# A change to a kernel

A Trainium2 kernel in raw Bass. Each change is traced through the code before it is run; then its result is given, and at the end why.

## The inputs

From the reference program:

~~~python
D_MODEL = 1024
BATCH = 1
SEQ = 256
DEPTH = 2
CHUNK = 64
N_A_LAYERS = DEPTH // 2
N_B_LAYERS = DEPTH - N_A_LAYERS
SSM_EXPAND = 2
D_INNER = SSM_EXPAND * D_MODEL
SSM_HEAD_DIM = 64
SSM_HEADS = D_INNER // SSM_HEAD_DIM
SSM_GROUPS = 8
SSM_HEADS_PER_GROUP = SSM_HEADS // SSM_GROUPS
D_STATE = 128
D_CONV = 4
CONV_DIM = D_INNER + 2 * SSM_GROUPS * D_STATE
D_IN_PROJ = 2 * D_INNER + 2 * SSM_GROUPS * D_STATE + SSM_HEADS
DT_MIN = 1e-3
DT_MAX = 1e-1
SB_HEADS = 16
SB_HEAD_DIM = D_MODEL // SB_HEADS
SB_WIDTH = SB_HEADS * SB_HEAD_DIM
Q_BLOCK = 128
D_FF = 4 * D_MODEL
DEEPNORM_ALPHA = (2 * DEPTH) ** 0.25
DEEPNORM_BETA = (8 * DEPTH) ** -0.25
LN_EPS = 1e-5
RMS_EPS = 1e-5
DEPTH_2 = 1
H_A = 8
HD_A = 64
W_A = H_A * HD_A
MOBA_BLOCK = 256
MOBA_TOPK = 3
Q_CHUNK = 64
NUM_BUCKETS = 32
MAX_EXACT = NUM_BUCKETS // 2
MAX_DISTANCE = 128
H_B = 4
HD_B = 128
W_B = H_B * HD_B
CONV_K = 4
DN_CHUNK = 64
N_GROUPS = 4
EXPERTS_PER_GROUP = 8
TOPK_IN_GROUP = 2
D_FF_EXPERT = 256
def setup_inputs(seed=0):
    out = dict(first_inputs(seed))
    for name, value in second_inputs(seed + 1).items():
        if name != "x":
            out[name + "_2"] = value
    return out
def setup_inputs(seed=0):
    import zlib
    import numpy as np
    out = dict(_drawn_inputs(seed))
    spreads = {}
    factors = {'ssm_conv_b': 3.473,
     'rel_bias_2': 3.225,
     'final_norm_w_2': 7.716,
     'norm1_w_2': 8.0,
     'norm2_w_2': 5.204,
     'b_mod_2': 3.135,
     'onorm_w_2': 8.0,
     'b_rg_2': 8.0,
     'b_re_2': 45.626}
    for name, (base, spread) in spreads.items():
        noise = np.random.default_rng([zlib.crc32(name.encode()), seed]).standard_normal(out[name].shape)
        drawn = base * np.exp(spread * noise) if base else spread * noise
        out[name] = jnp.asarray(drawn.astype(out[name].dtype))
    for name, factor in factors.items():
        out[name] = (out[name] * factor).astype(out[name].dtype)
    return out
~~~

## The kernel

This version passes the check below. Parts that the changes do not touch are left out, as marked.

~~~python
from contextlib import ExitStack
import concourse.bass as bass
from concourse import mybir
F32 = mybir.dt.float32
F32R = mybir.dt.float32r
ACT = mybir.ActivationFunctionType
ALU = mybir.AluOpType
AX_X = mybir.AxisListType.X
P = 128
T = 256
TT = T // P
D = 1024
KD = D // P
# ... lines 14 to 93 left out
def gate_up_at(e, half):
    return at("moe", gate_up_index(e, half))
def down_at(e):
    return at("moe", down_index(e))
RAW_FROM = gate_up_at(0, 1) + 1
# ... lines 99 to 113 left out
DENSE = (4, 3)
# ... lines 115 to 135 left out
def build(nc, x, weights, small, consts, levels, onehot, cols, rows, ln_rows, rms_rows, b_mod, rel_bias, out):
    with ExitStack() as ctx:
# ... lines 138 to 142 left out
        PS = ctx.enter_context(nc.psum_tensor("banks", [P, 8, 512], F32))
# ... lines 144 to 149 left out
        hTh = mem("hT_hi", 104, [P, KD, T], F32R)
        hTl = mem("hT_lo", 112, [P, KD, T], F32R)
# ... lines 152 to 162 left out
        before = const[:, slice(*CONST["before"])]
# ... lines 164 to 176 left out
        small_raw = mem("w_small", 188, [P, KD * SMALL_W])
        small_hi = mem("w_small_hi", 203, [P, KD * SMALL_W], F32R)
        small_lo = mem("w_small_lo", 205.375, [P, KD * SMALL_W], F32R)
        wsh = small_hi[:, :].rearrange("p (k n) -> p k n", k=KD)
        wsl = small_lo[:, :].rearrange("p (k n) -> p k n", k=KD)
# ... lines 182 to 274 left out
        hgT = [mem("group_T0", 104, [P, KD, 8 * SLOTS]), mem("group_T1", 136, [P, KD, 8 * SLOTS])]
# ... lines 276 to 294 left out
        S = Signals()
# ... lines 296 to 301 left out
        def bank(n, m=1):
# ... lines 303 to 339 left out
        def _(act):
# ... lines 341 to 744 left out
            act.wait_ge(S["unit_done"], gate_up_at(0, 1) + 1)
            for t in range(TT):
                A(gbuf[0][:, 256 * t:256 * t + 256], PS[:, DENSE[t], 0:256], ACT.Silu).then_inc(S["g_silu"], 1)
# ... lines 748 to 750 left out
            def sparse():
                for n in range(0, KD, 2):
# ... lines 753 to 778 left out
            def every():
# ... lines 780 to 786 left out
                for e in range(EXPERTS):
                    if e:
                        for half in range(2):
                            split_m(gate_up_at(e, half))
                        act.wait_ge(S["unit_done"], gate_up_at(e, 1) + 1)
# ... lines 792 to 816 left out
        def _(pe):
            mm = pe.matmul
            def product(out, a, b, start, stop):
                mm(out, a[0], b[0], start=start, stop=False)
                mm(out, a[0], b[1], start=False, stop=False)
                return mm(out, a[1], b[0], start=False, stop=stop)
            def split_unit(u, ks):
                pe.wait_ge(S["w_lo_done"], u + 1)
                v = u - RAW_FROM
                parts = (hi[u % RING], lo[u % RING]) if v < 0 else (hi_m[v % 2], lo_m[v % RAW_RING])
                return [t[:, :].rearrange("p (k f) -> p k f", k=ks) for t in parts]
            def half_T(u, c, xT, out):
                if u == 0 and c == 0:
                    w = [t[0][:, :].rearrange("p (k f) -> p k f", k=KD) for t in (hi, lo)]
                else:
                    w = split_unit(u, KD)
                for k in range(KD):
                    if u == 0 and c == 0 and k % 2 == 0:
                        pe.wait_ge(*(S["w_lo_done"], 1) if k == 6 else (S["first_lo"], k // 2 + 1))
                    last = product(out, [t[:, k, c * P:(c + 1) * P] for t in w], [f(k) for f in xT], k == 0,
                                   k == KD - 1)
# ... lines 838 to 841 left out
            def tile_N(u, t, xT, k0, ks, outs, start, stop, middle=None, ready=None):
                w = split_unit(u, ks)
                for c in range(4 // ks):
                    for k in range(ks):
                        if ready:
                            ready(k0 + k)
                        last = product(outs[c][t], [f(k0 + k)[:, t * P:(t + 1) * P] for f in xT],
# ... lines 849 to 871 left out
            def to_T(r, source, ready, banks=4):
# ... lines 873 to 881 left out
                pe.wait_ge(S["tr_lo"], 4 * r + 4)
# ... lines 883 to 887 left out
            hT = tiles(hTh, hTl)
# ... lines 889 to 891 left out
            def small_tile(out, t, c0, n):
                for k in range(KD):
                    last = product(out, [f(k)[:, t * P:(t + 1) * P] for f in hT],
                                   [s[:, k, c0:c0 + n] for s in (wsh, wsl)], k == 0, k == KD - 1)
                return last
            def small_rows(b, c0, n):
                for k in range(KD):
                    last = product(PS[0:n, b, 0:T], [s[:, k, c0:c0 + n] for s in (wsh, wsl)], [f(k) for f in hT],
                                   k == 0, k == KD - 1)
# ... lines 901 to 906 left out
            def in_unit(n):
                unit_T(at("in", n), hT, [PS[:, n % 4, c * T:(c + 1) * T] for c in range(2)])
            def z_half(n, c):
                if c == 0:
                    pe.wait_ge(*(S["conv_done"], 14) if n == 0 else (S["z_done"], max(n - 1, 1)))
                last = half_T(at("in", 16 + n), c, hT, PS[:, (1, 7)[n % 2], c * T:(c + 1) * T])
# ... lines 913 to 1008 left out
            out_tile(1, 1).then_inc(S["unit_done"], 1)
            out_tile(5, 0)
            group_sums(GROUPS - 1)
            out_tile(5, 1).then_inc(S["unit_done"], 1)
# ... lines 1013 to 1016 left out
            out_tile(3, 1).then_inc(S["unit_done"], 1)
            out_tile(7, 1, lambda last: to_T_half(0, 0, h, 0, 0)).then_inc(S["unit_done"], 1)
# ... lines 1019 to 1022 left out
            def mlp(m, r, between, last_middle):
                outs = [[PS[:, 4 + 2 * c + t, :] for t in range(TT)] for c in range(2)]
                def up_tile(e, t, middle=None):
                    w = split_unit(up_at(m, e), KD)
                    for k in range(KD):
                        if k % 4 == 0:
                            pe.wait_ge(S["tr_lo"], 4 * r + 2 * t + k // 4 + 1)
                        last = product(PS[:, t, T * e:T * e + T], [f(k)[:, t * P:(t + 1) * P] for f in hT],
                                       [s[:, k, :] for s in w], k == 0, k == KD - 1)
# ... lines 1032 to 1039 left out
                def up(e):
                    pe.wait_ge(*(S["act_lo"], CHUNKS * m + e - 3) if e in (4, 5) else
                               (S["relu_done"], CHUNKS * m + (2 if e == 3 else e - 3)))
                    unit_T(up_at(m, e), hT, [PS[:, (e + 2) % 4, c * T:(c + 1) * T] for c in range(2)])
# ... lines 1044 to 1056 left out
                up_tile(0, 1).then_inc(S["unit_done"], 1)
# ... lines 1058 to 1061 left out
                half_T(up_at(m, 2), 0, hT, PS[:, 0, 0:T])
                rows_to_T(1)
                half_T(up_at(m, 2), 1, hT, PS[:, 0, T:2 * T]).then_inc(S["unit_done"], 1)
# ... lines 1065 to 1071 left out
                down_tile(CHUNKS - 2, 1).then_inc(S["unit_done"], 1)
                down_tile(CHUNKS - 1, 1, last_middle).then_inc(S["unit_done"], 1)
# ... lines 1074 to 1077 left out
            def v_tile(n, t):
                pe.wait_ge(S["tr_lo"], 8 + 2 * t + n % 2 + 1)
                return tile_N(at("v", n), t, hT, 4 * (n % 2), 4, [[PS[:, 4 + 2 * (n // 2) + c, :] for c in range(TT)]],
# ... lines 1081 to 1090 left out
                v_tile(n, 1).then_inc(S["unit_done"], 1)
            def kq_unit(i, bank):
                unit_T(kq_at(i), hT, [PS[:, bank, c * T:(c + 1) * T] for c in range(2)])
# ... lines 1094 to 1131 left out
            v_tile(2, 1).then_inc(S["unit_done"], 1)
            sb_scores(1)
            v_tile(3, 0)
            v_tile(3, 1).then_inc(S["unit_done"], 1)
# ... lines 1136 to 1150 left out
                    o_tile(0, 1).then_inc(S["unit_done"], 1)
# ... lines 1152 to 1158 left out
            o_tile(2, 1).then_inc(S["unit_done"], 1)
# ... lines 1160 to 1162 left out
            o_tile(1, 1).then_inc(S["unit_done"], 1)
            o_tile(3, 1, lambda last: to_T_half(0, 0, h, 8, 0)).then_inc(S["unit_done"], 1)
# ... lines 1165 to 1172 left out
            def va_zb_tile(n, t):
                pe.wait_ge(S["tr_lo"], 16 + 2 * t + n % 2 + 1)
                return tile_N(at(("va", "zb")[n // 2], n % 2), t, hT, 4 * (n % 2), 4,
# ... lines 1176 to 1188 left out
                va_zb_tile(n, 1).then_inc(S["unit_done"], 1)
            va_zb_tile(3, 0)
            va_zb_tile(3, 1).then_inc(S["unit_done"], 1)
# ... lines 1192 to 1194 left out
            for n in range(4):
                unit_T(at(("qa", "ka")[n // 2], n % 2), hT, [PS[:, n, c * T:(c + 1) * T] for c in range(2)])
# ... lines 1197 to 1199 left out
            def conv2_half(i):
# ... lines 1201 to 1203 left out
                last = half_T(at("conv2", n), c, hT, PS[:, 6 + n % 2, c * T:(c + 1) * T])
                if c == 1:
                    last.then_inc(S["unit_done"], 1)
            def gate_tile(n, t):
# ... lines 1208 to 1212 left out
                last = tile_N(at("gate", n), t, hT, 4 * (n % 2), 4, [[PS[:, 6 + b, :] for b in range(TT)]], n % 2 == 0,
# ... lines 1214 to 1318 left out
                    if m >= 2:
                        wait(pe, S["xt_copied"], 2 * (m - 2) + t - 1)
                        for n in range(H_B):
                            last = pe.transpose(tr_bank(0, 4 + t)[:, n, :], Xi[:, 4 * t + n, :], ident)
                        last.then_inc(S["xt_tr"], 1)
                for t in range(TT):
                    pe.wait_ge(S["u_read"], 2 * m + t - 1)
                    wait(pe, S["xt_copied"], 2 * (m - 1) + t - 1)
                    if m < 6:
                        four(2 + t, t, lambda n: XiT[:, n, :], lambda n: Ub[:, n, :]).then_inc(S["v_mm"], 1)
                    else:
                        four(4 + t, t, lambda n: Ub[:, n, :], lambda n: XiT[:, n, :]).then_inc(S["v_mm"], 1)
            pe.wait_ge(S["x_upd"], 14)
            four(2, 0, lambda n: XiT[:, n, :], lambda n: R[:, n, :]).then_inc(S["vn_mm"], 1)
            gate_tile(4, 0)
            pe.wait_ge(S["vn_sb"], 1)
            four(3, 0, lambda n: kd[:, n, :], lambda n: vn0[:, n, :]).then_inc(S["vn_mm"], 1)
            gate_tile(4, 1)
            pe.wait_ge(S["vn_sb"], 2)
            four(0, 0, lambda n: tile(4 + n, 1), lambda n: S1[:, n, :]).then_inc(S["ks_mm"], 1)
            four(1, 0, lambda n: tile(n, 1), lambda n: S1[:, n, :]).then_inc(S["ks_mm"], 1)
            four(4, 0, lambda n: PT[:, n, :], lambda n: vn0[:, n, :]).then_inc(S["o_mm"], 1)
            gate_tile(5, 0)
            pe.wait_ge(S["r1_done"], 1)
            four(2, 1, lambda n: XiT[:, n, :], lambda n: R[:, n - 4, :]).then_inc(S["vn_mm"], 1)
            gate_tile(5, 1)
            pe.wait_ge(S["vn_sb"], 3)
            four(5, 1, lambda n: PT[:, n, :], lambda n: R[:, n - 4, :]).then_inc(S["o_mm"], 1)
            for n in (6, 7):
                for t in range(TT):
                    gate_tile(n, t)
            pe.wait_ge(S["o_step"], 2)
            for t in range(TT):
                for n in range(H_B):
                    last = pe.transpose(tr_bank(0, 4 + t)[:, n, :], ob[:, t, n * P:(n + 1) * P], ident)
                last.then_inc(S["delta_tr"], 1)
            for n in range(2):
                unit_N(at("up_a", n), tiles(yaTh, yaTl), 0, 4, [[PS[:, 2 * n + t, :] for t in range(TT)]], True, True)
            pe.wait_ge(S["yb_lo"], 2)
            pe.wait_ge(S["gate_read"], 8)
            def up_b_tile(n, t):
                return tile_N(at("up_b", n), t, tiles(ybTh, ybTl), 0, 4, [[PS[:, 4 + 2 * n + b, :] for b in range(TT)]],
                              True, True)
            up_b_tile(0, 0)
            up_b_tile(1, 0).then_inc(S["tile_done"], 1)
            up_b_tile(0, 1).then_inc(S["unit_done"], 1)
            to_T_tile(5, 0, mm_a, 20, 0)
            up_b_tile(1, 1).then_inc(S["unit_done"], 1)
            def wout2_tile(n, t):
                pe.wait_ge(S["tr_lo"], 20 + 2 * t + n % 2 + 1)
                return tile_N(at("wout2", n), t, hT, 4 * (n % 2), 4, [[PS[:, 2 * (n // 2) + c, :] for c in range(TT)]],
                              n % 2 == 0, n % 2 == 1)
            wout2_tile(0, 0)
            wout2_tile(1, 0)
            to_T_tile(5, 1, mm_a, 20, 0)
            wout2_tile(2, 0)
            wout2_tile(3, 0).then_inc(S["tile_done"], 1)
            for n in range(2):
                wout2_tile(n, 1).then_inc(S["unit_done"], 1)
            to_T_tile(6, 0, hn, 24, 0)
            for n in range(2, 4):
                wout2_tile(n, 1).then_inc(S["unit_done"], 1)
            def dense(half, t, middle=None):
                return tile_N(gate_up_at(0, half), t, hT, 4 * half, 4, [[PS[:, b, :] for b in DENSE]], half == 0,
                              half == 1, middle)
            def ranks(last):
                pe.wait_ge(S["rt_done"], 1)
                m = [picked[:, t, :] for t in range(TT)]
                mm(PS[:, 2, 0:32], before, m[0], start=True, stop=True)
                mm(PS[:, 2, 32:64], ones, m[0], start=True, stop=False)
                mm(PS[:, 2, 32:64], before, m[1], start=False, stop=True)
                mm(PS[:, 2, 64:96], ones, m[0], start=True, stop=False)
                mm(PS[:, 2, 64:96], ones, m[1], start=False, stop=True).then_inc(S["small_mm"], 1)
            def logits_and_dense():
                pe.wait_ge(S["tr_lo"], 24 + 2)
                w = split_unit(gate_up_at(0, 0), 4)
                for k in range(KD):
                    x = [f(k)[:, 0:P] for f in hT]
                    product(PS[:, 0, 0:36], x, [s[:, k, 40:76] for s in (wsh, wsl)], k == 0, k == KD - 1)
                    if k < 4:
# ... lines 1399 to 1417 stand in the diff
                    for i, part in enumerate((hnh, hnl)):
                        last = mm(PS[:, bank, :], part[:, t, n * P:(n + 1) * P],
                                  choose[g % 2][:, t, :, :].rearrange("p e s -> p (e s)"),
                                  start=t == 0 and i == 0, stop=t == 1 and i == 1)
                last.then_inc(S["ch_mm"], 1)
            pe.wait_ge(S["hn_lo"], 2)
            pe.wait_ge(S["select"], 1)
            for n in range(4):
                chunk(0, n, FIRST_CHUNK_BANKS[n])
            def sparse():
                def raw_unit(v, ks):
                    pe.wait_ge(*unit_ready(v))
                    return raw_m[v % RAW_RING][:, :].rearrange("p (k f) -> p k f", k=ks)
                def gate_up(p):
                    g, j = divmod(p, 4)
                    x = hgT[g % 2]
                    for half in range(2):
                        if p == 0:
                            w = raw_unit(half, 4).rearrange("p k (i h f) -> p k h i f", i=2, h=2)
                            own = [(64, [w[:, k, h, :, :] for k in range(4)]) for h in range(2)]
                        else:
                            own = [(128 * j + 64 * n, [raw_unit(6 * p - 2 + 2 * n + half, 4)[:, k, :] for k in range(4)])
                                   for n in range(2)]
                        for k in range(4):
                            kk = 4 * half + k
                            if p == 0:
                                pe.wait_ge(*((S["ch_dve"], kk // 2 + 1) if kk % 2 else (S["ch_act"], kk // 2 + 1)))
                            for n, (c, w) in enumerate(own):
                                o = PS[64 * n:64 * n + 64, 0, 0:256 if p == 0 else 512]
                                last = mm(o, x[:, kk, c:c + 64], w[k], start=kk == 0, stop=kk == 7)
                        last.then_inc(S["unit_done"], 3 if p and half else 1)
                def spread_T(p):
                    g, j = divmod(p, 4)
                    pe.wait_ge(S["select"], 2 * g + 2)
                    for t in range(TT):
                        last = pe.transpose(PS[:, 1, T + t * P:T + (t + 1) * P],
                                            weigh[:, t, 2 * j:2 * j + 2, :].rearrange("p e s -> p (e s)"), ident)
                    last.then_inc(S["st_mm"], 1)
                def gated_T(p):
                    pe.wait_ge(S["s_ready"], p + 1)
                    if p == 0:
                        pe.wait_ge(S["gu_done"], 2)
                        for c in range(2):
                            for t in range(TT):
                                mm(PS[:, 1, 64 * c:64 * c + 64], ubuf[0][:, 256 * t + c * P:256 * t + (c + 1) * P],
                                   choose[0][:, t, 0, :].bitcast(F32), start=t == 0, stop=t == 1)
                    pe.wait_ge(S["gu_done"], 2 + p + 1)
                    for c in range(1 if p == 0 else 2):
                        o = P if p == 0 else c * P
                        last = pe.transpose(PS[:, 1, o:o + P], ge[:, c * P:(c + 1) * P], ident)
                    last.then_inc(S["e_tr"], 1)
                def down(p):
                    pe.wait_ge(S["pair_act"], 2 * p + 2)
                    wait(pe, S["yg_sb"], 2 * p)
                    if p < 12:
                        pe.wait_ge(S["ch_act"], 4 + p + 1)
                        pe.wait_ge(S["ch_dve"], 4 + p + 1)
                    w = [raw_unit(6 * p + 2 + n, 2) for n in range(2)]
                    for c in range(2):
                        for k in range(2):
                            for n in range(2):
                                o = PS[64 * n:64 * n + 64, DOWN_BANKS[c], :]
                                last = mm(o, eT[:, k, 64 * n:64 * n + 64], w[n][:, k, 512 * c:512 * c + 512],
                                          start=k == 0, stop=k == 1)
                        last.then_inc(*((S["half_down"], 1) if c == 0 else (S["unit_done"], 2)))
                def scattered(p):
                    for c in range(2):
                        pe.wait_ge(S["yg_lo"], 2 * p + c + 1)
                        for t in range(TT):
                            for i, part in enumerate((yh, yl)):
                                last = mm(PS[:, OUT_Y[t][c], :], spread[p % 2][:, t * P:(t + 1) * P],
                                          part[:, 512 * c:512 * c + 512], start=p == 0 and i == 0,
                                          stop=p == EXPERT_PAIRS - 1 and i == 1)
                            if p == EXPERT_PAIRS - 1:
                                last.then_inc(S["sc_mm"], 1)
                    if p < EXPERT_PAIRS - 1:
                        last.then_inc(S["sc_mm"], 1)
                for n in range(4, KD):
                    pe.wait_ge(*((S["ch_dve"], n // 2 - 1) if n % 2 else (S["ch_act"], n // 2 - 1)))
                    chunk(0, n, FIRST_CHUNK_BANKS[n % 4])
# ... lines 1498 to 1517 left out
            def every():
# ... lines 1519 to 1532 left out
                for e in range(EXPERTS):
                    if e:
                        pe.wait_ge(S["gu_done"], gated_by(e - 1))
                        for half in range(2):
                            unit_N(gate_up_at(e, half), hT, 4 * half, 4, [[PS[:, t, :] for t in range(TT)]], half == 0,
# ... lines 1538 to 1549 left out
        def _(dve):
# ... lines 1551 to 1558 left out
            def tr_low(r, n, bank):
                dve.wait_ge(S["tr_hi"], 4 * r + n + 1)
                a = (slice(None), slice(4 * (n % 2), 4 * (n % 2) + 4), slice(n // 2 * P, (n // 2 + 1) * P))
                tt(hTl[a], tr_bank(n, bank), hTh[a].bitcast(F32), ALU.subtract).then_inc(S["tr_lo"], 1)
# ... lines 1563 to 2133 left out
            def sparse():
                for n in range(1, KD, 2):
                    chunk(0, n, FIRST_CHUNK_BANKS[n % 4])
                    if n == 3:
                        for t in range(TT):
                            dve.wait_ge(S["g_silu"], t + 1)
                            s = slice(256 * t, 256 * t + 256)
                            tt(ubuf[0][:, s], PS[:, DENSE[t], 256:512], gbuf[0][:, s], ALU.mult).then_inc(S["gu_done"], 1)
# ... lines 2142 to 2168 left out
            def every():
# ... lines 2170 to 2174 left out
                for e in range(EXPERTS):
                    if e:
                        for half in range(2):
                            split_m(gate_up_at(e, half))
                    for t in range(TT):
                        dve.wait_ge(S["g_silu"], gated_by(e - 1) + t + 1)
                        s = slice(256 * t, 256 * t + 256)
                        stt(ubuf[e % 2][:, s], PS[:, t if e else DENSE[t], 256:512], comb[:, t, e:e + 1], gbuf[e % 2][:, s],
# ... lines 2183 to 2213 left out
        def _(pool):
# ... lines 2215 to 2248 left out
            pool.wait_ge(S["tr_lo"], 4 + 4)
# ... lines 2250 to 2304 left out
def _pack(np, inputs):
    units = []
    def wide(w):
        units.extend(_tiles(w[:, n:n + 256], KD) for n in range(0, w.shape[1], 256))
# ... lines 2309 to 2311 left out
    def mlp(w1, w2):
        for j in range(CHUNKS + 1):
            if j < CHUNKS:
                units.append(_tiles(w1[:, 256 * j:256 * j + 256], KD))
# ... lines 2316 to 2353 left out
    cols = np.concatenate([
# ... lines 2355 to 2359 left out
        inputs["c_2"].reshape(KD, P).T], 1)
# ... lines 2361 to 2365 left out
    return {"x": inputs["x"][0], "weights": np.stack(units), "small": _tiles(small, KD), "cols": cols,
# ... lines 2367 to 2396 left out
~~~

## The check

Each version is built for the chip and then run in the instruction-level simulator with its race detector on. The run must end, and the outputs must be finite and agree with the reference within bounds. A version can fail by a data race, a semaphore race, a deadlock, NaN or inf, wrong values, a read of memory that it has not written, or a refusal by the build. The simulator fills memory that was never written with NaN and refuses most reads of bytes that still belong to an earlier tile.

## Change 1, to the kernel above

~~~diff
--- before.py
+++ after.py
@@ -1399,19 +1399,21 @@
                         product(PS[:, DENSE[0], :], x, [s[:, k, :] for s in w], k == 0, False)
             logits_and_dense()
             to_T_tile(6, 1, hn, 24, 0)
-            pe.wait_ge(S["tr_lo"], 24 + 4)
+            pe.wait_ge(S["tr_lo"], 24 + 3)
             w = split_unit(gate_up_at(0, 0), 4)
             x = [[f(k)[:, P:T] for f in hT] for k in range(KD)]
             def dense_part(k):
-                return product(PS[:, DENSE[1], :], x[k], [s[:, k, :] for s in w], k == 0, False)
+                product(PS[:, DENSE[1], :], x[k], [s[:, k, :] for s in w], k == 0, False)
+            dense_part(0)
+            dense_part(1)
             for k in range(KD):
+                if k == 4:
+                    pe.wait_ge(S["tr_lo"], 24 + 4)
+                    dense_part(2)
                 last = product(PS[:, 0, 64:100], x[k], [s[:, k, 40:76] for s in (wsh, wsl)], k == 0, k == KD - 1)
-                if k in (2, 5):
-                    dense_part(k // 3)
             last.then_inc(S["small_mm"], 1)
-            dense_part(2)
-            dense_part(3).then_inc(S["unit_done"], 1)
-            dense(1, 0)
+            dense_part(3)
+            dense(0, 1).then_inc(S["unit_done"], 1)
             dense(1, 1, ranks).then_inc(S["unit_done"], 1)
             def chunk(g, n, bank):
                 for t in range(TT):
~~~

### Trace

1. The diff, in order.
   - The wait before the second token tile drops from `tr_lo >= 28` to `tr_lo >= 27`.
   - `dense_part` no longer returns its instruction. It writes `PS[:, DENSE[1], :]`, which is bank 3 (`DENSE = (4, 3)`).
   - `dense_part(0)` and `dense_part(1)` move ahead of the logits loop, which writes bank 0, columns 64:100.
   - At k = 4 the loop gains `pe.wait_ge(S["tr_lo"], 24 + 4)` and `dense_part(2)`. The old calls at k = 2 and k = 5 go.
   - After the loop comes `dense_part(3)` without an increment.
   - `dense(1, 0)` becomes `dense(0, 1).then_inc(S["unit_done"], 1)`.

2. The weaker wait. `tr_low(r, n, bank)` fills `hTl[:, 4*(n%2) : 4*(n%2)+4, (n//2)*P : ...]` and increments `tr_lo`, after waiting `tr_hi >= 4*r + n + 1`. With r = 6:
   - n = 2 covers k 0..3 of tokens 128..255 and makes 27.
   - n = 3 covers k 4..7 of the same tokens and makes 28.

   Is any k >= 4 read at 27? `dense_part(0)` and `dense_part(1)` read `x[0]` and `x[1]`. The loop trips k = 0..3 read `x[0]`..`x[3]`. Trip k = 4 waits for 28 before its product, and trip 7 is behind that same wait. `dense_part(2)` and `dense_part(3)` read k = 2 and 3. The operand reads are therefore covered by the two waits.

3. Bank 3 is now written at 27 rather than 28. Its earlier tenant is `wout2_tile(2, 1)` / `wout2_tile(3, 1)`, bank `2*(n//2) + t` = 3. The rows `hn` of tile 1 derive from that result, and the transposes behind `tr_lo` 27 consume `hn`. Could the n = 3 transpose itself lie in bank 3, still being read by the subtract in `tr_low`? That would be a conflict under the Trainium skill's PSUM rule that two engines may not touch one bank and quadrant together. The bodies of `tr_bank` and `to_T_tile` are left out, so the bank of n = 3 is not shown. This stays open as a possible data race and cannot carry the verdict.

4. Bank 0 in the loop. Trip 0 issues `start=True` at columns 64:100 while the first tile's logits sit in columns 0:36. The Trainium skill's PSUM page says such a start clears written-bits over the bank, not data. The columns 0:36 group had its last product at k = 7 in `logits_and_dense`, so it needs no more accumulation. The reader of those logits is left out, so whether it is finished at 27 cannot be read here.

5. Bank 3 accumulation. `dense_part(0)` starts the group and parts 1, 2 and 3 add, giving k = 0..3 for tile 1. Logits products in between go to bank 0 and clear nothing in bank 3. After `dense_part(3)` the bank holds the first half for tokens 128..255, complete.

6. The replaced call. The definition is
   `def dense(half, t, middle=None): return tile_N(gate_up_at(0, half), t, hT, 4 * half, 4, [[PS[:, b, :] for b in DENSE]], half == 0, half == 1, middle)`.
   - The removed `dense(1, 0)` means half = 1, t = 0: unit `gate_up_at(0, 1)`, k 4..7, tokens 0..127, into `outs[0][0]` = bank 4.
   - The new `dense(0, 1)` means half = 0, t = 1: unit `gate_up_at(0, 0)`, k 0..3, tokens 128..255, into `outs[0][1]` = bank 3, with the start argument true.

   Does the repeat double bank 3? The start argument is true and the group is restarted at its first k; the end of that `product` line is left out. With the flag on the first product, the written-bits are cleared and the half is recomputed, so bank 3 returns to the same sum. `dense(1, 1, ranks)` then adds k 4..7 with start false and stop true. Under that reading, on the chip bank 3 ends right and four products are only duplicated.

7. Bank 4. `logits_and_dense` writes it with `product(PS[:, DENSE[0], :], x, [s[:, k, :] for s in w], k == 0, False)` under `if k < 4:`. Trips k = 0..3 contribute the first half for tokens 0..127, never with stop. Does anything else add k 4..7? The calls of `dense` after the change are `dense(0, 1)` and `dense(1, 1, ranks)`, both with t = 1 and both to bank 3. The printed code after them goes on to `chunk` and no more dense products. Bank 4 therefore lacks the half of the contraction over k 4..7.

8. Who reads bank 4? ScalarE, after `act.wait_ge(S["unit_done"], gate_up_at(0, 1) + 1)`, runs `A(gbuf[0][:, 256 * t:256 * t + 256], PS[:, DENSE[t], 0:256], ACT.Silu)` for t = 0 and 1. VectorE then multiplies `PS[:, DENSE[t], 256:512]` by `gbuf[0]` into `ubuf[0]`. At t = 0 both factors are partial. The `sparse` branch feeds `ubuf[0]` to `gated_T(0)`, which gathers the chosen tokens. The `every` branch scales it by `comb[:, t, e:e + 1]`. Both branches are affected. The values are finite and were written, so neither NaN nor an unwritten read arises. On a chip an unclosed group raises nothing by the skill: `last_mm` has no observable effect on hardware.

9. Semaphores. Old count: one increment after `dense_part(3)`, one after `dense(1, 1)`. New count: one after `dense(0, 1)`, one after `dense(1, 1)`. The totals agree, so `gate_up_at(0, 1) + 1` is reached. The first increment follows the last use of unit `gate_up_at(0, 0)`, and the second follows every use of unit `gate_up_at(0, 1)`. `split_unit` inside `dense(0, 1)` waits `w_lo_done` for a unit already ready, and its buffer is not released before that increment. No deadlock follows, and `small_mm` keeps its single increment on the loop's last product.

10. Weighing. The loss of the second half for tokens 0..127 of expert 0 occurs on every schedule. On a chip it reaches the output for each of those tokens that routes to expert 0, with an error of the size of the expert's own result. The possible bank 3 conflict of step 3 would be met earlier, but it rests on a left-out mapping. The forecast is a run that ends with finite, wrong values.

Verdict before the run: it gives wrong values (chance of passing: 4 in 100).

### Result

The version failed with a data race.

~~~text
PsumBankConflict: PSUM bank conflict (core 0): PE WRITE(banks) and the earlier Activation READ(banks) both use PSUM bank 3, partitions 0-31, and nothing orders them: the earlier instruction is Activation instruction #582 and engine PE is only synchronized with Activation instructions through #581.
Prior Instruction I-1935 : ACT Activation wait:S[tr_done]>=28 out=[dt.float32r@hT_hi_68_set+1152:[[2048, 128], [256, 4], [1, 128]]] in=[dt.float32@banks_set+1536:[[4096, 128], [1, 512]], 0, 1, 0] func=ActivationFunctionType.Copy  update:S[tr_hi]++1
Current Instruction I-9481 :  PE Matmult wait:S[w_lo_done]>=143 out=[dt.float32@banks_set+1536:[[4096, 128], [1, 512]]] in=[dt.float32r@w_hi4_65_set:[[2048, 128], [1, 512]], dt.float32r@hT_hi_68_set+128:[[2048, 128], [1, 128]]] start_tensor_calc=True stop_tensor_calc=False tile_size=(128, 128) tile_position=(0, 0) 
~~~

## Trying a fix

Step 3 left this open: Activation #582 reads offset 1536, bank 3, for `tr_hi` 28, while PE I-9481, `dense_part(0)`, waits only for `tr_lo` 27. Bank 3 writes need 28; bank 0 logits do not. Step 7's missing `dense(1, 0)` is restored, replacing duplicate `dense(0, 1)`.

~~~diff
--- before.py
+++ after.py
@@ -1404,15 +1404,14 @@
             x = [[f(k)[:, P:T] for f in hT] for k in range(KD)]
             def dense_part(k):
-                product(PS[:, DENSE[1], :], x[k], [s[:, k, :] for s in w], k == 0, False)
-            dense_part(0)
-            dense_part(1)
+                return product(PS[:, DENSE[1], :], x[k], [s[:, k, :] for s in w], k == 0, False)
             for k in range(KD):
                 if k == 4:
                     pe.wait_ge(S["tr_lo"], 24 + 4)
-                    dense_part(2)
+                    for j in range(3):
+                        dense_part(j)
                 last = product(PS[:, 0, 64:100], x[k], [s[:, k, 40:76] for s in (wsh, wsl)], k == 0, k == KD - 1)
             last.then_inc(S["small_mm"], 1)
-            dense_part(3)
-            dense(0, 1).then_inc(S["unit_done"], 1)
+            dense_part(3).then_inc(S["unit_done"], 1)
+            dense(1, 0)
             dense(1, 1, ranks).then_inc(S["unit_done"], 1)
             def chunk(g, n, bank):
~~~

The first bank 3 write now follows `tr_lo` 28, whose subtract follows `tr_hi` 28, so both readers are finished. The early logits touch bank 0 and read only k 0..3. Bank 4 regains k 4..7, and `unit_done` still gains two. The remaining risk is an unseen bank 0 reader between 27 and 28; the printed `small_mm` increment comes only after both token tiles, which makes that unlikely. Chance of passing: 93 in 100.

The patched version passed the check.

The pass confirms the order on bank 3 in the simulator; the patched version was not run on a chip. The patch cures the fault. It gives up the two early `dense_part` calls, and keeps the wait for 27 and the logits of k 0..3 behind it. Restoring `dense(1, 0)` was not tested alone, so the pass does not prove that hunk necessary. That no unfinished reader of bank 0 intervenes was a guess about left-out lines when the patch was written; the race detector reported none in the patched run.

## Why change 1 failed

The deciding rule is in `tr_low`: for n = 2 it waits `tr_hi` 27 and then raises `tr_lo` to 27. That count orders PE after the ScalarE copy of n = 2, not after that of n = 3. The old wait for 28 kept the PE write of bank 3 behind both the copy and the VectorE subtract of n = 3.

A chip could be harmed too (not run): by the Trainium skill's PSUM page, a TensorE write and a ScalarE read on one bank and quadrant at once raise `PSUM_COLLISION` and spoil the data. The early write can also overwrite the transpose before it is copied.

The trace in hindsight. Step 3 asked the right question, whether "the n = 3 transpose itself" lies in bank 3, then said it "cannot carry the verdict". Step 10 ranked the lost half of bank 4 first, although it granted that the conflict would be met earlier.

The body of `tr_bank` is not printed, but its use points to the answer. The slice in `tr_low` holds 4 × 128 fp32 values per partition, a whole bank for each n; the call is `to_T_tile(6, 1, hn, 24, 0)`, with base 0, so before the run n = 3 could be suspected on one of banks 0 to 3, bank 3 included. The message settles it: the copy reads `banks_set+1536`, bank 3, and writes `hT_hi` from offset 1152, which is k = 4, token 128, the slice of n = 3. The last use of bank 3 before `dense_part(0)` was therefore this transpose and its readers, not the `wout2_tile` results that step 3 gave as the earlier tenant. Step 2 checked the dropped count for operands only. Step 3 also named only the subtract, while the copy behind `tr_hi` reads the bank as well.

Steps 7 and 8 hold as code reading: no printed line of the failing version adds k 4..7 for tokens 0..127 to bank 4 (its run stopped before the outputs). In the patched version `dense(1, 0)` supplies that half.

To carry over. When a semaphore wait before a PSUM write is lowered, check which pending reads and writes of the destination bank the dropped count covered, on ScalarE and VectorE both, besides the operands. Where transposes fill one bank per index, derive the bank from the index and base before setting the suspicion aside.
